# A change to a kernel

A Trainium2 kernel in raw Bass. Each change is traced through the code before it is run; then its result is given, and at the end why.

## The inputs

From the reference program:

~~~python
D_MODEL = 1024
BATCH = 1
SEQ = 256
DEPTH = 2
N_MIXERS = 3
HEAD_DIM = 64
N_HEADS = D_MODEL // HEAD_DIM
D_FF = 2816
RMS_EPS = 1e-6
ROPE_THETA = 10000.0
BLOCK_Q = 128
NEG = -1e30
NSA_GROUPS = 4
NSA_REP = N_HEADS // NSA_GROUPS
NSA_CMP_LEN = 32
NSA_CMP_STRIDE = 16
NSA_CMP_HIDDEN = 2 * HEAD_DIM
NSA_SLC_LEN = 64
NSA_TOPK = 16
NSA_WINDOW = 512
NSA_SLC_QBLOCK = 32
NSA_FORCE_BONUS = 1e4
SWA_KV_HEADS = 2
SWA_REP = N_HEADS // SWA_KV_HEADS
SWA_WINDOW = 128
FOX_HEADS = N_HEADS
N_A = len(range(0, DEPTH, N_MIXERS))
N_B = len(range(1, DEPTH, N_MIXERS))
N_C = len(range(2, DEPTH, N_MIXERS))
Q_WIDTH = N_HEADS * HEAD_DIM
NSA_KV_WIDTH = 3 * 2 * NSA_GROUPS * HEAD_DIM
NSA_IN = Q_WIDTH + NSA_KV_WIDTH + 3 * N_HEADS
SWA_IN = Q_WIDTH + 2 * SWA_KV_HEADS * HEAD_DIM
FOX_IN = 3 * FOX_HEADS * HEAD_DIM + FOX_HEADS
DEPTH_2 = 1
ATTN_HEADS = 8
ATTN_WIDTH = D_MODEL // 2
ATTN_HEAD_DIM = ATTN_WIDTH // ATTN_HEADS
MLSTM_HEADS = 4
MLSTM_WIDTH = D_MODEL - ATTN_WIDTH
def setup_inputs(seed=0):
    out = dict(first_inputs(seed))
    for name, value in second_inputs(seed + 1).items():
        if name != "x":
            out[name + "_2"] = value
    for name, value in third_inputs(seed + 2).items():
        if name != "x":
            out[name + "_3"] = value
    return out
def setup_inputs(seed=0):
    import zlib
    import numpy as np
    out = dict(_drawn_inputs(seed))
    spreads = {}
    factors = {'nsa_ck_pe': 2.844,
     'norm_gains_3': 4.643,
     'gla_w_gate_up_3': 3.509,
     'gla_b_gate_3': 8.0,
     'gla_head_norm_3': 8.0}
    for name, (base, spread) in spreads.items():
        noise = np.random.default_rng([zlib.crc32(name.encode()), seed]).standard_normal(out[name].shape)
        drawn = base * np.exp(spread * noise) if base else spread * noise
        out[name] = jnp.asarray(drawn.astype(out[name].dtype))
    for name, factor in factors.items():
        out[name] = (out[name] * factor).astype(out[name].dtype)
    return out
~~~

## The kernel

This version passes the check below. Parts that the changes do not touch are left out, as marked.

~~~python
from contextlib import ExitStack
import numpy as np
import concourse.bass as bass
from concourse import mybir
from concourse.alu_op_type import AluOpType as ALU
F32 = mybir.dt.float32
F32R = mybir.dt.float32r
U32 = mybir.dt.uint32
ACT = mybir.ActivationFunctionType
AX = mybir.AxisListType
P = 128
TOKENS = 256
TT = TOKENS // P
D = 1024
KC = D // P
HEAD = 64
HEADS = D // HEAD
# ... lines 18 to 21 left out
BLK = 512
# ... lines 23 to 37 left out
def constant_table():
    i = np.arange(P)
    row, col = i[:, None], i[None, :]
# ... lines 41 to 55 left out
    tok = np.arange(TOKENS).reshape(TT, P).T[:, :, None]
# ... lines 57 to 91 left out
def part_of(n):
    return slice(n * BLK, (n + 1) * BLK)
class Signal:
    def __init__(self, sem):
        self.sem, self.planned = sem, 0
    def plan(self, n):
        base = self.planned
        self.planned += n
        return base
def wait_all(eng, pairs):
    for sem, value in pairs:
        if value > 0:
            eng.wait_ge(sem, value)
class Core:
# ... lines 106 to 109 left out
        def sig(name):
            return Signal(ctx.enter_context(nc.semaphore(name)))
        def split(name, *shape):
            return ctx.enter_context(nc.sbuf_tensor(name, [P, *shape], F32R))
        self.sb, self.sig = sb, sig
# ... lines 115 to 118 left out
        self.feat_hi = split("feat_hi", KC, TOKENS)
        self.feat_lo = split("feat_lo", KC, TOKENS)
        self.in_hi = split("in_hi", RING, UNIT)
        self.in_lo = split("in_lo", RING, UNIT)
# ... lines 123 to 128 left out
        at = nc.sbuf_base
        self.proj = sb("proj", TT, PROJ_COLS)
# ... lines 131 to 137 left out
        at = nc.sbuf_base
        self.arena = sb("arena", ARENA)
# ... lines 140 to 146 left out
        at = nc.sbuf_base - 4 * 2 * KC * TOKENS
        self.before_r = placed("before_r", at, F32R, 2, P)
        self.ident_r = placed("ident_r", at + 4 * 2 * P, F32R, P)
        self.feat2_hi = placed("feat2_hi", at, F32R, KC, TOKENS)
        self.feat2_lo = placed("feat2_lo", at + 4 * KC * TOKENS, F32R, KC, TOKENS)
        self.duo = [ctx.enter_context(nc.psum_tensor(f"duo{i}", [P, 2, 512], F32)) for i in range(4)]
        self.bank = [self.duo[i // 2][:, i % 2, :] for i in range(8)]
# ... lines 154 to 164 left out
        self.turn_hi = sig("turn_hi")
        self.turn_lo = sig("turn_lo")
# ... lines 167 to 175 left out
        self.acc_read_act = sig("acc_read_act")
        self.acc_read_dve = sig("acc_read_dve")
# ... lines 178 to 194 left out
        self.turned = sig("turned")
# ... lines 196 to 202 left out
    def c(self, name, lo=0, hi=None):
        at, n = CONST_COLS[name]
        return self.const[:, at + lo:at + (n if hi is None else hi)]
    def stat(self, name, lo=0, n=TT):
        at = STAT_AT[name] + lo
# ... lines 208 to 210 left out
    def col(self, name, chunk, n=1):
        at, _ = COL_AT[name]
        return self.cols[:, at + chunk:at + chunk + n]
    def dve_link(self, dve, ins):
        self.dve_n += 1
        ins.then_inc(self.dve_step.sem, 1)
        dve.wait_ge(self.dve_step.sem, self.dve_n)
# ... lines 218 to 224 left out
        pool.wait_ge(self.pool_step.sem, self.pool_n)
class Stage:
    def __init__(self, core, before):
        self.k, self.before = core, before.done if before else []
        self.feeds = before
        self.done = self.before
# ... lines 231 to 236 stand in the diff
        pass
    def vector(self, dve):
        pass
    def gpsimd(self, pool):
        pass
    def sync(self, sp):
        pass
def split_hi(k, act, landed, used, hi_ready, raw, hi, g, m, n):
    s = g % RING
    act.wait_ge(landed[s].sem, m * (16 // RING) + 16 * (g // RING + 1))
    if not isinstance(m, int) or g + m >= RING:
        act.wait_ge(used.sem, m + g - RING + 1)
    act.copy(hi[:, s, 0:n], raw[:, s, 0:n]).then_inc(hi_ready.sem, 1)
def split_lo(k, dve, hi_ready, lo_ready, raw, hi, lo, g, m, n):
    s = g % RING
    dve.wait_ge(hi_ready.sem, m + g + 1)
    dve.tensor_tensor(lo[:, s, 0:n], raw[:, s, 0:n], hi[:, s, 0:n].bitcast(F32), ALU.subtract).then_inc(lo_ready.sem, 1)
def in_hi(k, act, g, m=0):
    split_hi(k, act, k.in_landed, k.in_used, k.in_hi_ready, k.ring_in, k.in_hi, g, m, UNIT)
def in_lo(k, dve, g, m=0):
    split_lo(k, dve, k.in_hi_ready, k.in_lo_ready, k.ring_in, k.in_hi, k.in_lo, g, m, UNIT)
def in_lo_half(k, dve, g, half):
# ... lines 259 to 262 left out
    ins = dve.tensor_tensor(k.in_lo[:, s, part], k.ring_in[:, s, part], k.in_hi[:, s, part].bitcast(F32), ALU.subtract)
# ... lines 264 to 266 left out
    def __init__(self, core, before):
        super().__init__(core, before)
        self.u0 = core.in_units
        self.done = []
    def scalar(self, act):
        for i in range(RING):
            in_hi(self.k, act, self.u0 + i)
    def vector(self, dve):
        for i in range(RING):
            in_lo(self.k, dve, self.u0 + i)
class Load(Stage):
    EARLY = P + TOKENS
    early_hi, early_lo = 0, 0
    def __init__(self, core, before=None):
        super().__init__(core, before)
        core.ident_landed.plan(32)
        core.consts_landed.plan(16)
        for half in core.x_landed:
            half.plan(16)
        self.done = [(core.ident_landed.sem, 32)]
# ... lines 287 to 304 left out
    def sync(self, sp):
# ... lines 306 to 309 left out
        for n in range(2):
            sp.dma_start(k.x[:, :, part_of(n)], k.dram["x"].rearrange("(t p) d -> p t d", p=P)[:, :, part_of(n)]).then_inc(k.x_landed[n].sem, 16)
class ConstWait(Stage):
    def __init__(self, core, before):
        super().__init__(core, before)
# ... lines 315 to 318 left out
    def scalar(self, act):
        self._wait(act)
    def vector(self, dve):
        self._wait(dve)
    def gpsimd(self, pool):
        self._wait(pool)
class Store(Stage):
    def __init__(self, core, before):
        super().__init__(core, before)
        self.stored = core.sig("stored")
    def sync(self, sp):
        k = self.k
        out = k.dram["out"].rearrange("(t p) d -> p t d", p=P)
        for i, (t, n) in enumerate(REGIONS):
            self.feeds.wait_x(sp, i + 1)
            sp.dma_start(out[:, t, part_of(n)], k.x[:, t, part_of(n)]).then_inc(self.stored.sem, 16)
        sp.wait_ge(self.stored.sem, 16 * len(REGIONS))
class Turn(Stage):
    def __init__(self, core, before, src, dst, chunks, scale=None, shift=None):
        super().__init__(core, before)
        self.src, self.dst, self.chunks, self.scale, self.shift = src, dst, chunks, scale, shift
        assert chunks % 2 == 0
        self.banks = chunks // 2
        self.t0 = core.turned.plan(self.banks)
        self.a0 = core.turn_read_act.plan((self.banks + 1) // 2)
        self.d0 = core.turn_read_dve.plan(self.banks // 2)
        self.done = [(core.turn_read_act.sem, self.a0 + (self.banks + 1) // 2),
                     (core.turn_read_dve.sem, self.d0 + self.banks // 2)]
    def tensor(self, pe):
        k = self.k
        wait_all(pe, self.before)
        for b in range(self.banks):
            if b >= 4:
                if b % 2 == 0:
                    pe.wait_ge(k.turn_read_act.sem, self.a0 + b // 2 - 1)
                else:
                    pe.wait_ge(k.turn_read_dve.sem, self.d0 + b // 2 - 1)
# ... lines 356 to 359 left out
            last.then_inc(k.turned.sem, 1)
    def _read(self, eng, is_act, b):
# ... lines 362 to 365 left out
        for j in range(2):
            c = 2 * b + j
            out, src = self.dst[:, c, :], k.bank[b % 4][:, j * TOKENS:(j + 1) * TOKENS]
# ... lines 369 to 378 left out
    def scalar(self, act):
        wait_all(act, self.before)
        for b in range(0, self.banks, 2):
            act.wait_ge(self.k.turned.sem, self.t0 + b + 1)
            self._read(act, True, b).then_inc(self.k.turn_read_act.sem, 1)
    def vector(self, dve):
        wait_all(dve, self.before)
        for b in range(1, self.banks, 2):
            dve.wait_ge(self.k.turned.sem, self.t0 + b + 1)
            self._read(dve, False, b).then_inc(self.k.turn_read_dve.sem, 1)
def feat_wait(pe, stage, c):
    each = stage.feeds.feat_each
    if each and c % each == 0:
        pe.wait_ge(stage.k.turn_lo.sem, stage.feeds.l0 + c // each + 1)
class Feed(Stage):
    def __init__(self, core, before, gain, after_ffn, for_silu=False, for_relu=False):
        super().__init__(core, before)
# ... lines 396 to 401 stand in the diff
        self.s0, self.q0 = core.squares_ready.plan(1), core.squares_dve_ready.plan(1)
        self.r0 = core.rstd_ready.plan(1)
        self.hr0 = core.half_rstd_ready.plan(int(for_silu))
        self.e0 = core.eps_scaled.plan(int(for_relu))
        self.done = [(core.turn_lo.sem, self.l0 + KC)]
    def home(self, c):
        k = self.k
        if self.after_ffn:
            return k.bank[4 + c][:, 0:TOKENS] if c < 4 else k.bank[c - 4][:, 0:TOKENS]
        return k.bank[c % 4][:, (c // 4) * TOKENS:(c // 4 + 1) * TOKENS]
    def turn(self, pe, half):
        k = self.k
        self.feeds.wait_x(pe, 2 * (half + 1))
        for c in range(4 * half, 4 * half + 4):
            if half and not self.after_ffn:
                pe.wait_ge(k.turn_lo.sem, self.l0 + c - 3)
            for t in range(TT):
                last = pe.transpose(self.home(c)[:, t * P:(t + 1) * P], k.x[:, t, c * P:(c + 1) * P], k.c("ident"))
            last.then_inc(k.turned.sem, 1)
    def hi(self, act, c):
        k = self.k
        act.wait_ge(k.turned.sem, self.t0 + c + 1)
        act.activation(self.feat_hi[:, c, :], self.home(c), ACT.Copy, scale=k.col(self.gain, c)).then_inc(k.turn_hi.sem, 1)
    def lo(self, dve, c):
        k = self.k
        dve.wait_ge(k.turn_hi.sem, self.h0 + c + 1)
        dve.scalar_tensor_tensor(self.feat_lo[:, c, :], self.home(c), k.col(self.gain, c), self.feat_hi[:, c, :].bitcast(F32),
                                 ALU.mult, ALU.subtract).then_inc(k.turn_lo.sem, 1)
    def scalar(self, act):
        k = self.k
        for c in range(self.feeds.early_hi, 4):
            self.hi(act, c)
        self.feeds.late_hi(act)
        for c in range(4, KC):
            self.hi(act, c)
        self.feeds.wait_x(act, 3)
        act.activation(k.y[:, 0, :], k.x[:, 0, :], ACT.Square, accum_out=k.stat("squares", 0, 1)).then_inc(k.squares_ready.sem, 1)
    def vector(self, dve):
        k = self.k
        for c in range(self.feeds.early_lo, KC):
            self.lo(dve, c)
        self.feeds.late_lo(dve)
        self.feeds.wait_x(dve, 4)
        dve.tensor_tensor_reduce(k.y[:, 1, :], k.x[:, 1, :], k.x[:, 1, :], 1.0, 0.0,
                                 ALU.mult, ALU.add, k.stat("squares", 1, 1)).then_inc(k.squares_dve_ready.sem, 1)
    def gpsimd(self, pool):
# ... lines 448 to 451 left out
        pool.tensor_tensor(k.stat("rstd"), k.stat("mean"), k.minus_half[:, 0:TT], ALU.pow).then_inc(k.rstd_ready.sem, 1)
        if self.for_silu:
            pool.wait_ge(k.rstd_ready.sem, self.r0 + 1)
            pool.tensor_scalar(k.stat("half_rstd"), k.stat("rstd"), 0.5, 0.0, ALU.mult, ALU.add).then_inc(k.half_rstd_ready.sem, 1)
# ... lines 456 to 458 left out
    def wait_rstd(self, eng):
        eng.wait_ge(self.k.rstd_ready.sem, self.r0 + 1)
    def rstd(self, t):
        return self.k.stat("rstd", t, 1)
class FeatTurn(Stage):
    def __init__(self, core, before, src, scale=None, shift=None):
        super().__init__(core, before)
        self.src, self.scale, self.shift = src, scale, shift
        self.banks = KC // 2
        self.feat_each = 2
        self.t0, self.h0, self.l0 = core.turned.plan(self.banks), core.turn_hi.plan(self.banks), core.turn_lo.plan(self.banks)
        self.done = [(core.turn_lo.sem, self.l0 + self.banks)]
    def tensor(self, pe):
        k = self.k
        wait_all(pe, self.before)
        for b in range(self.banks):
# ... lines 475 to 477 left out
            last.then_inc(k.turned.sem, 1)
    def scalar(self, act):
        k = self.k
        wait_all(act, self.before)
        for b in range(self.banks):
# ... lines 483 to 485 left out
            else:
                for c in (2 * b, 2 * b + 1):
                    out, src = k.feat_hi[:, c, :], k.bank[b][:, (c % 2) * TOKENS:(c % 2 + 1) * TOKENS]
# ... lines 489 to 493 left out
    def vector(self, dve):
        k = self.k
        wait_all(dve, self.before)
        for b in range(self.banks):
# ... lines 498 to 501 left out
            else:
                for c in (2 * b, 2 * b + 1):
                    out, src = k.feat_lo[:, c, :], k.bank[b][:, (c % 2) * TOKENS:(c % 2 + 1) * TOKENS]
# ... lines 505 to 512 left out
def feat_from(k, dve, value, lo_chunk, hi_chunk):
    hi, lo = k.feat_hi[:, lo_chunk:hi_chunk, :], k.feat_lo[:, lo_chunk:hi_chunk, :]
    k.dve_link(dve, dve.tensor_copy(hi, value))
    return dve.tensor_tensor(lo, value, hi.bitcast(F32), ALU.subtract)
class Rstd(Stage):
    def __init__(self, core, before, src, groups, width, out=None, row=None, row_home=None):
        super().__init__(core, before)
        self.row_home = row_home
        self.src, self.groups, self.width, self.out = src, groups, width, out
# ... lines 522 to 527 left out
        self.done = [(core.normed_dve.sem, self.n0 + groups)]
# ... lines 529 to 560 left out
    def vector(self, dve):
# ... lines 562 to 569 left out
        for g in range(self.groups):
            rstd = k.small[:, 16 + g:17 + g]
# ... lines 572 to 588 left out
        self.m0, self.f0 = core.mean_ready.plan(1), core.factor_ready.plan(1)
        self.l0 = core.row_landed.plan(16)
        self.x0 = core.x_ready.plan(4)
        self.done = [(core.x_ready.sem, self.x0 + 4)]
# ... lines 593 to 650 left out
class FeedForward(Stage):
    early_hi, early_lo = 0, 2
    def __init__(self, core, before, w_in, w_down, silu, how, free, last=False, gate=None):
        super().__init__(core, before)
        self.last, self.free, self.gate = last, free, gate
        self.w_in, self.w_down, self.silu, self.how = core.dram[w_in], core.dram[w_down], silu, how
# ... lines 657 to 660 left out
        self.feat_hi, self.feat_lo = (before.feat_hi, before.feat_lo) if isinstance(before, Feed) else (core.feat_hi, core.feat_lo)
        self.late_scale = silu and isinstance(before, Feed)
        self.u0, self.w0 = core.in_units, core.down_units
# ... lines 664 to 677 left out
    def acc(self, t, n):
        return self.k.bank[t * 2 + n][:]
# ... lines 680 to 718 left out
        hi, lo = k.in_hi[:, s, w], k.in_lo[:, s, w]
# ... lines 720 to 816 left out
    def _units(self, eng, split_in, split_down, use, after_two=None):
# ... lines 818 to 832 left out
    def scalar(self, act):
        k = self.k
        wait_all(act, self.free)
        self._units(act, in_hi, self._down_hi, self._activate, self.gate.scalar if self.gate else None)
        if self.how != "norm":
            in_hi(k, act, self.late)
    def _multiply(self, dve, m, j):
        k, n = self.k, TOKENS if self.silu else 2 * TOKENS
        up, whole, hi = k.bank[4 + j][:, 512 - n:512], k.act[:, j, 0:n], k.hid_hi[:, j, 0:n]
        if self.late_scale:
# ... lines 843 to 845 left out
            dve.wait_ge(k.in_used.sem, m + (self.u0 + j + 1))
# ... lines 847 to 854 left out
        dve.tensor_tensor(k.hid_lo[:, j, 0:n], whole, hi.bitcast(F32), ALU.subtract).then_inc(k.hid_ready.sem, 1)
    def _diagonals(self, dve):
        k = self.k
        self.feeds.wait_rstd(dve)
        for t in range(TT):
            dve.tensor_scalar(self.diagonal[:, t, :], k.c("ident"), self.feeds.rstd(t), None, ALU.mult).then_inc(k.diagonal_ready.sem, 1)
    def _residual(self, dve, i):
        k, (t, n) = self.k, REGIONS[i]
        x, acc = k.x[:, t, part_of(n)], self.acc(t, n)
# ... lines 864 to 869 left out
    def vector(self, dve):
# ... lines 871 to 875 left out
        if self.how == "half_rstd":
            dve.wait_ge(k.half_rstd_ready.sem, self.feeds.hr0 + 1)
        else:
            self.gate.wait_row(dve)
# ... lines 880 to 884 left out
                    self.follow.lo(dve, c)
            self._residual(dve, i)
        if not self.follow:
            in_lo(k, dve, self.late)
def gated_add(k, dve, acc, t, n):
    part = part_of(n)
    k.dve_link(dve, dve.tensor_tensor(k.y[:, t, part], acc, k.row[:, part], ALU.mult))
# ... lines 892 to 917 stand in the diff
    def wait_acc(self, eng, t, b):
        if t == 0:
            eng.wait_ge(self.k.acc_ready.sem, self.ar0 + b + 1)
        else:
            eng.wait_ge(self.k.in_used.sem, self.u0 + 2 * b + 2)
    def wait_region(self, eng, i):
        t, n = REGIONS[i]
# ... lines 925 to 927 left out
    def late_hi(self, act):
        in_hi(self.k, act, self.late)
    def late_lo(self, dve):
        in_lo(self.k, dve, self.late)
    def sync(self, sp):
        k = self.k
        for b, (lo, hi) in enumerate(self.blocks):
            for h in range(2):
                g = self.u0 + 2 * b + h
                s = g % RING
                if g >= RING:
                    sp.wait_ge(k.in_lo_ready.sem, g - RING + 1)
                sp.dma_start(k.ring_in[:, s, :].rearrange("p (c n) -> p c n", c=4)[:, :, 0:hi - lo],
                             self.w[h * BLK:(h + 1) * BLK, lo:hi].rearrange("(c p) n -> p c n", p=P)).then_inc(k.in_landed[s].sem, 16)
    def tensor(self, pe):
        k = self.k
        if not self.feeds.feat_each:
# ... lines 945 to 952 stand in the diff
                pe.wait_ge(k.in_lo_ready.sem, g + 1)
                w_hi = k.in_hi[:, s, :].rearrange("p (c n) -> p c n", c=4)[:, :, 0:hi - lo]
                w_lo = k.in_lo[:, s, :].rearrange("p (c n) -> p c n", c=4)[:, :, 0:hi - lo]
                for t in range(TT):
                    out = self.acc(t, b)
                    for c in range(4):
# ... lines 959 to 976 stand in the diff
                self.gate.tensor(pe)
    def scalar(self, act):
        k = self.k
        scale = self.feeds if isinstance(self.feeds, Feed) else None
        if not isinstance(self.feeds, Feed):
            wait_all(act, self.before)
        for b, (lo, hi) in enumerate(self.blocks):
            if b == 1 and self.how == "add" and self.follow:
                for c in range(self.early_hi):
                    self.follow.hi(act, c)
            in_hi(k, act, self.u0 + 2 * b + 2)
            if self.how == "store":
# ... lines 989 to 991 left out
                out = self.dst[:, 0, lo:hi]
# ... lines 993 to 996 left out
                last.then_inc(k.acc_read_act.sem, 1)
# ... lines 998 to 1012 left out
    def vector(self, dve):
        k = self.k
        scale = self.feeds if isinstance(self.feeds, Feed) else None
# ... lines 1016 to 1019 left out
        for b, (lo, hi) in enumerate(self.blocks):
# ... lines 1021 to 1024 left out
            if self.how == "store":
# ... lines 1026 to 1033 left out
                last.then_inc(k.acc_read_dve.sem, 1)
# ... lines 1035 to 1054 left out
        self.done = [(core.rope_done.sem, self.r0 + self.dsts)]
# ... lines 1056 to 1064 left out
        for t, at, q, _, heads in self._views():
# ... lines 1066 to 1073 left out
        for t, at, q, _, heads in self._views():
# ... lines 1075 to 1078 left out
        for t, at, q, dsts, heads in self._views():
# ... lines 1080 to 1083 left out
    def __init__(self, q, k, v, gate=None):
        self.q, self.k, self.v, self.gate = q, k, v, gate
class Attention(Stage):
    def __init__(self, core, before, groups, mask, at, out, sinks=None, opener=None):
# ... lines 1088 to 1104 left out
        self.done = [(k.att_out.sem, self.out0 + len(groups))]
# ... lines 1106 to 1109 left out
        bank = k.bank[j % 2]
# ... lines 1111 to 1125 left out
        bank = k.bank[4 + g % 2]
# ... lines 1127 to 1131 left out
        pT, lo = self.pT[j % 2], slot * HEAD
# ... lines 1133 to 1151 left out
        for t, lo, hi in ((0, 0, P), (1, P, 3 * P)):
# ... lines 1153 to 1155 left out
        scale = HEAD ** -0.5
# ... lines 1157 to 1188 left out
        scale = HEAD ** -0.5
# ... lines 1190 to 1208 left out
class StickBreaking(Stage):
# ... lines 1210 to 1221 left out
        self.feat_each = 1
        self.z0, self.ab0, self.lg0 = k.sb_scored.plan(n), k.sb_abs.plan(n), k.sb_logs.plan(n)
        self.sp0, self.sum0, self.w0 = k.sb_softplus.plan(n), k.sb_sums.plan(n), k.sb_weights.plan(n)
        self.pv0, self.h0, self.l0 = k.sb_valued.plan(n), k.turn_hi.plan(n), k.turn_lo.plan(n)
        self.c0 = k.sb_consts.plan(2)
        self.done = [(k.turn_lo.sem, self.l0 + n)]
# ... lines 1228 to 1231 left out
        bank = [k.bank[2 * (i % 3) + odd] for odd in range(2)]
# ... lines 1233 to 1252 left out
        bank, w = k.bank[6 + i % 2], self.w[i % 2]
# ... lines 1254 to 1259 left out
    def tensor(self, pe):
# ... lines 1261 to 1263 left out
        for step in range(n + 2):
# ... lines 1265 to 1271 left out
            if step >= 2:
                pe.wait_ge(k.sb_weights.sem, self.w0 + step - 1)
                if step >= 4:
                    pe.wait_ge(k.turn_lo.sem, self.l0 + step - 3)
                self._values(pe, step - 2)
    def scalar(self, act):
        k, n = self.k, self.n
        wait_all(act, self.before)
        act.copy(k.ident_r[:], k.c("ident")).then_inc(k.sb_consts.sem, 1)
        act.copy(k.before_r[:], k.c("beforeadd").unsqueeze(1).broadcast_to([P, 2, P])).then_inc(k.sb_consts.sem, 1)
        act.preload_act_table_set("natural_log_exp_and_others")
        for step in range(n + 3):
# ... lines 1284 to 1289 left out
            if step >= 3:
                i = step - 3
                act.wait_ge(k.sb_valued.sem, self.pv0 + i + 1)
                act.copy(k.feat_hi[:, i, :], k.bank[6 + i % 2][:, 0:TOKENS]).then_inc(k.turn_hi.sem, 1)
# ... lines 1294 to 1298 left out
    def vector(self, dve):
        k, n = self.k, self.n
        wait_all(dve, self.before)
        for step in range(n + 3):
# ... lines 1303 to 1308 left out
            if step < n:
                dve.wait_ge(k.sb_scored.sem, self.z0 + step + 1)
                if step >= 2:
                    dve.wait_ge(k.sb_softplus.sem, self.sp0 + step - 1)
                dve.tensor_scalar(self.e[step % 2].bitcast(U32), self._pair(step).bitcast(U32), 0x7FFFFFFF, None, ALU.bitwise_and).then_inc(k.sb_abs.sem, 1)
            if step >= 3:
                i = step - 3
# ... lines 1316 to 1341 stand in the diff
        self.out, self.a, self.b, self.silu = out, a, b, silu
        self.s0 = core.silu_ready.plan(TT if silu else 0)
        self.d0 = core.product_done.plan(TT)
        self.done = [(core.product_done.sem, self.d0 + TT)]
    def scalar(self, act):
        if self.silu:
            wait_all(act, self.before)
            for t in range(TT):
                act.activation(self.a(t), self.a(t), ACT.Silu).then_inc(self.k.silu_ready.sem, 1)
    def vector(self, dve):
        wait_all(dve, self.before)
        for t in range(TT):
            if self.silu:
                dve.wait_ge(self.k.silu_ready.sem, self.s0 + t + 1)
            dve.tensor_tensor(self.out(t), self.a(t), self.b(t), ALU.mult).then_inc(self.k.product_done.sem, 1)
def heads_view(k, at, chunks):
    return k.arena[:, at:at + chunks * TOKENS].rearrange("p (c n) -> p c n", c=chunks)
def o_to_x(core, before, w_out, how):
    turn = FeatTurn(core, before, lambda t, c: core.y[:, t, c * P:(c + 1) * P])
    return [turn, Linear(core, turn, w_out, how)]
def stick_breaking(core, before, w_qkv, w_o):
    k = core
    proj = Linear(k, before, w_qkv, "store", dst=k.proj)
    qk = heads_view(k, 0, 16)
    turn = Turn(k, proj, lambda t, c: k.proj[:, t, c * P:(c + 1) * P], qk, 16,
                scale=lambda c: HEAD ** -0.5 if c < KC else 1.0)
    rows = lambda h: slice((h % 2) * HEAD, (h % 2 + 1) * HEAD)
    att = StickBreaking(k, turn, lambda h: qk[rows(h), h // 2, :], lambda h: qk[rows(h), KC + h // 2, :],
                        lambda h, t: k.proj[:, t, 2 * D + h * HEAD:2 * D + (h + 1) * HEAD], 16 * TOKENS)
# ... lines 1371 to 1382 stand in the diff
    sinks = Sinks(k, proj, 18000)
    kd = k.arena[:, 10000:10000 + 512].rearrange("p (t g two d) -> p t g two d", t=TT, g=2, two=2)
    view = lambda lo, n: (lambda t: k.proj[:, t, lo:lo + n * HEAD].rearrange("p (n d) -> p n d", d=HEAD))
    rope = Rope(k, sinks, [(view(0, 16), [view(0, 16)], 16),
                           (view(D, 2), [lambda t: kd[:, t, :, 0, :], lambda t: kd[:, t, :, 1, :]], 2)], 11000)
    qk = heads_view(k, 0, 10)
    turn = Turn(k, rope, lambda t, c: k.proj[:, t, c * P:(c + 1) * P] if c < KC
                else kd[:, t, c - KC, :, :].rearrange("p two d -> p (two d)"), qk, 10)
    rows = lambda h: slice((h % 2) * HEAD, (h % 2 + 1) * HEAD)
    def job(h):
        g = h // 8
        return Job(lambda t: qk[rows(h), h // 2, t * P:(t + 1) * P], lambda lo, hi: qk[rows(h), KC + g, lo:hi],
                   lambda t: k.proj[:, t, D + 128 + g * HEAD:D + 128 + (g + 1) * HEAD])
    att = Attention(k, turn, [[(s, job(4 * g + s)) for s in range(4)] for g in range(4)], "window", 2560, k.y,
                    sinks=lambda j, neg: sinks.minus(j) if neg else sinks.plain(j))
    return [proj, sinks, rope, turn, att] + o_to_x(k, att, "swa_w_out", "add")
class Sinks(Stage):
    def __init__(self, core, before, at):
        super().__init__(core, before)
        self.s = core.arena[:, at:at + 32]
        self.l0 = core.row_landed.plan(16)
        self.n0 = core.sinks_ready.plan(1)
        self.done = self.before + [(core.sinks_ready.sem, self.n0 + 1)]
# ... lines 1406 to 1409 left out
    def gpsimd(self, pool):
# ... lines 1411 to 1413 left out
        pool.wait_ge(k.row_landed.sem, self.l0 + 16)
        pool.tensor_scalar(self.s[:, 16:32], self.s[:, 0:16], -1.0, None, ALU.mult).then_inc(k.sinks_ready.sem, 1)
def more_signals(k):
# ... lines 1417 to 1445 left out
    k.cmp_keys = k.sig("cmp_keys")
    k.cmp_keys_read = k.sig("cmp_keys_read")
    k.cmp_scored = k.sig("cmp_scored")
    k.cmp_probs_in = k.sig("cmp_probs_in")
    k.cmp_probs = k.sig("cmp_probs")
    k.cmp_turned = k.sig("cmp_turned")
# ... lines 1452 to 1458 stand in the diff
class Gates(Stage):
    def __init__(self, core, before, at):
        super().__init__(core, before)
        self.g = core.arena[:, at:at + TT * 48].rearrange("p (t n) -> p t n", t=TT)
        self.e0 = core.gate_exp.plan(1)
        self.d0 = core.gates_ready.plan(1)
        self.done = self.before + [(core.gates_ready.sem, self.d0 + 1)]
    def scalar(self, act):
        wait_all(act, self.before)
        act.activation(self.g[:], self.k.proj[:, :, 2560:2608], ACT.Exp, scale=-1.0).then_inc(self.k.gate_exp.sem, 1)
    def vector(self, dve):
        k = self.k
        dve.wait_ge(k.gate_exp.sem, self.e0 + 1)
        k.dve_link(dve, dve.tensor_scalar(self.g[:], self.g[:], 1.0, None, ALU.add))
        dve.reciprocal(self.g[:], self.g[:]).then_inc(k.gates_ready.sem, 1)
class Compress(Stage):
    def __init__(self, core, before, q, kT, vT, gates, at):
# ... lines 1476 to 1494 left out
        self.turned = self.w1[0].rearrange("p l h -> p (l h)")[:, 0:8 * P].rearrange("p (t g n) -> p t g n", t=TT, g=4)
# ... lines 1496 to 1508 left out
        self.done = [(k.cmp_turned_read.sem, self.tr0 + 2)]
# ... lines 1510 to 1552 left out
    def scalar(self, act):
        k = self.k
        wait_all(act, self.before)
        act.wait_ge(k.cmp_gelu.sem, self.gelu0 + 1)
        act.activation(self.hid[2], self.hid[1], ACT.Exp, scale=-2.0 * float(np.sqrt(2.0 / np.pi))).then_inc(k.cmp_act.sem, 1)
        act.wait_ge(k.cmp_probs_in.sem, self.pi0 + 1)
        act.activation(self.s, self.s, ACT.Exp).then_inc(k.cmp_act.sem, 1)
    def vector(self, dve):
        k, n = self.k, CMP_N
        wait_all(dve, self.before)
        for i, src in enumerate((self.kT, self.vT)):
# ... lines 1564 to 1590 left out
        half = HEADS // 2 * n
        for t in range(TT):
            for odd in range(2):
                mask = k.c("cmpadd", t * n, (t + 1) * n).unsqueeze(1).broadcast_to([P, HEADS // 2, n])
                src = k.bank[4 + odd][:, t * half:(t + 1) * half].rearrange("p (h n) -> p h n", n=n)
                ins = dve.scalar_tensor_tensor(s3[:, t * HEADS + odd:(t + 1) * HEADS:2, :], src, HEAD ** -0.5, mask, ALU.mult, ALU.add)
# ... lines 1597 to 1604 left out
        for t in range(TT):
            ok = k.c("cmp01", t * n, (t + 1) * n).unsqueeze(1).broadcast_to([P, HEADS, n])
            v = s3[:, t * HEADS:(t + 1) * HEADS, :]
            ins = dve.tensor_tensor(v, v, ok, ALU.mult)
# ... lines 1609 to 1621 left out
def nsa(core, before, spread):
    k = core
    proj = Linear(k, before, "nsa_w_in", "store", dst=k.proj, spread=spread)
# ... lines 1625 to 1633 left out
    T = heads_view(k, 0, 24)
    turn = Turn(k, twice, lambda t, c: k.proj[:, t, c * P:(c + 1) * P] if c < KC
# ... lines 1636 to 1638 left out
    at = 6144 + 4096 + 256 + 2048 + 480 + 2 + 60 + 1024 + 1024 + 480 + 128
# ... lines 1640 to 1648 left out
    def __init__(self, core, before, src, dst):
        super().__init__(core, before)
        self.src, self.dst = src, dst
        self.d0 = core.copies_done.plan(4)
        self.done = self.before + [(core.copies_done.sem, self.d0 + 4)]
    def scalar(self, act):
        wait_all(act, self.before)
        for t in range(TT):
            for i in range(2):
                act.copy(self.dst(t, i), self.src(t)).then_inc(self.k.copies_done.sem, 1)
# ... lines 1659 to 1668 left out
        self.spread = k.sig("mod_spread")
# ... lines 1670 to 1676 left out
    def __init__(self, core, before, mod, branch):
        super().__init__(core, before)
        self.mod, self.branch = mod, branch
        self.l0 = mod.loads
        mod.loads += 27
        self.s0 = mod.summed.plan(1)
# ... lines 1683 to 1716 left out
class ModSpread:
    def __init__(self, core, mod, branch, gain):
        self.k, self.mod, self.branch, self.gain = core, mod, branch, gain
        self.p0 = mod.spread.plan(1)
        mod.kept.plan(3)
# ... lines 1722 to 1732 left out
    def scalar(self, act):
        k, mod, b = self.k, self.mod, self.branch
        act.wait_ge(mod.spread.sem, b + 1)
        r = slice(32 * b, 32 * b + 1)
        half = 1.0 if b == 1 else 0.5
        for n in range(2):
            act.activation(mod.gate_rows[r, n * BLK:(n + 1) * BLK], k.bank[1 + n][r, :], ACT.Copy, bias=half, scale=half).then_inc(mod.kept.sem, 1)
    def vector(self, dve):
        k, mod, b = self.k, self.mod, self.branch
        dve.wait_ge(mod.spread.sem, b + 1)
        dve.tensor_copy(mod.columns[:, 3 * b, :], k.bank[0][:, 0:KC])
        dve.scalar_tensor_tensor(mod.columns[:, 3 * b + 1, :], k.bank[0][:, KC:2 * KC], 1.0, k.col(self.gain, 0, KC),
                                 ALU.add, ALU.mult).then_inc(mod.kept.sem, 1)
class GateRow:
    def __init__(self, core, mod, branch, banks):
        self.k, self.mod, self.branch, self.banks = core, mod, branch, banks
        self.p0 = core.gate_spread.plan(1)
        self.d0 = core.gate_row.plan(2)
# ... lines 1751 to 1757 left out
    def scalar(self, act):
        k = self.k
        act.wait_ge(k.gate_spread.sem, self.p0 + 1)
        for n in range(2):
            act.copy(k.row[:, n * BLK:(n + 1) * BLK], k.bank[self.banks[n]][:]).then_inc(k.gate_row.sem, 1)
    def wait_row(self, eng):
        eng.wait_ge(self.k.gate_row.sem, self.d0 + 2)
class Mlstm(Stage):
# ... lines 1766 to 1778 left out
        self.conv = take(4 * n).rearrange("p (c n) -> p c n", c=4)
# ... lines 1780 to 1794 left out
        self.gated = k.sig("m_gated").sem
# ... lines 1796 to 1808 left out
        self.rstd = k.sig("m_rstd").sem
        self.mean = k.sig("m_mean").sem
        self.done = [(self.normed, 1)]
# ... lines 1812 to 1821 left out
    def tensor(self, pe):
# ... lines 1823 to 1847 left out
        for h in range(4):
            if h:
                pe.wait_ge(self.weighted, h)
            spread = k.c("rowsel", h * P, (h + 1) * P)[0:4, :]
# ... lines 1852 to 1886 left out
    def vector(self, dve):
# ... lines 1888 to 1893 left out
        for tap, back in ((2, 1), (1, 2), (0, 3)):
            for c in range(4):
                acc = self.conv[:, c, back:n]
# ... lines 1897 to 1961 left out
    def __init__(self, core, before, hT, conv, zT):
        super().__init__(core, before)
        self.aT, self.hT, self.conv, self.zT = hT[:, 0:4, :], hT[:, 4:8, :], conv, zT
        self.s0 = core.silu_ready.plan(1)
        self.d0 = core.product_done.plan(1)
        self.done = self.before + [(core.product_done.sem, self.d0 + 1)]
    def scalar(self, act):
        wait_all(act, self.before)
        act.activation(self.zT, self.zT, ACT.Silu).then_inc(self.k.silu_ready.sem, 1)
# ... lines 1971 to 1980 left out
def hybrid(core, before, spread, gate):
    k = core
    proj = Linear(k, before, "w_in_2", "store", dst=k.proj, spread=spread, gate=gate)
    T = heads_view(k, 0, 16)
    cols = [0, 128, 256, 384, 512, 640, 768, 896] + [1536 + i * P for i in range(8)]
    turn = Turn(k, proj, lambda t, c: k.proj[:, t, cols[c]:cols[c] + P], T, 16)
# ... lines 1987 to 1992 left out
    half = lambda g: k.y[:, g, 0:512]
    rs = Rstd(k, lstm, half, TT, 512, out=half)
    hT = heads_view(k, 0, KC)
    gain = lambda c: k.col("attn_norm_2", c) if c < 4 else k.col("mlstm_norm_2", c - 4)
    back = Turn(k, rs, lambda t, c: k.y[:, t, c * P:(c + 1) * P], hT, KC, scale=gain)
    out = MlstmOut(k, back, hT, lstm.conv, T[:, 12:16, :])
    last = Linear(k, out, "w_out_2", "row")
    last.row_from = gate
# ... lines 2001 to 2014 left out
        self.gate = take(4 * n).rearrange("p (h n) -> p h n", h=4)
# ... lines 2016 to 2028 left out
        self.gated = k.sig("g_gated").sem
# ... lines 2030 to 2041 left out
        self.done = [(self.out_read, 4)]
# ... lines 2043 to 2098 left out
        k.act_link(act, act.activation(e, e, ACT.Exp, scale=-1.0))
# ... lines 2100 to 2152 left out
def gla(core, before):
    k = core
    proj = Linear(k, before, "gla_w_in_3", "store", dst=k.proj)
    T = heads_view(k, 0, 8)
    turn = Turn(k, proj, lambda t, c: k.proj[:, t, c * P:(c + 1) * P], T, 8, scale=lambda c: P ** -0.5 if c < 4 else 1.0)
# ... lines 2158 to 2160 left out
    prod = Product(k, rs, lambda t: k.y[:, t, :], lambda t: k.proj[:, t, 2 * D:3 * D], lambda t: k.y[:, t, :], silu=True)
    back = FeatTurn(k, prod, lambda t, c: k.y[:, t, c * P:(c + 1) * P], scale=lambda c: k.col("gla_head_norm_3", c))
    return [proj, turn, att, rs, prod, back, Linear(k, back, "gla_w_o_3", "norm")]
def network(core):
# ... lines 2165 to 2168 left out
    def glu(plan, name, free, after_ffn, norm, part=None):
        feed = Feed(k, plan[-1], norm, after_ffn, for_silu=True)
# ... lines 2171 to 2178 left out
    for l, mixer in enumerate((nsa, swa)):
# ... lines 2180 to 2182 left out
        feed = Feed(k, plan[-2] if l == 0 else plan[-1], f"mix_norm{l}", True)
# ... lines 2184 to 2187 left out
    gate = [GateRow(k, mod, 0, (6, 7)), GateRow(k, mod, 1, (0, 1)), GateRow(k, mod, 2, (6, 7))]
# ... lines 2189 to 2199 left out
    for i in range(4):
        feed = Feed(k, plan[-1], f"norm_gains_3_{i}0", True)
# ... lines 2202 to 2206 left out
        feed = Feed(k, plan[-1], f"norm_gains_3_{i}2", False, for_relu=True)
# ... lines 2208 to 2305 left out
~~~

## The check

Each version is built for the chip and then run in the instruction-level simulator with its race detector on. The run must end, and the outputs must be finite and agree with the reference within bounds. A version can fail by a data race, a semaphore race, a deadlock, NaN or inf, wrong values, a read of memory that it has not written, or a refusal by the build. The simulator fills memory that was never written with NaN and refuses most reads of bytes that still belong to an earlier tile. The race detector takes semaphore waits and drains, with what follows from them, as order. Queue order serves between TensorE's matmuls and transposes, except in the row-tile case below; on another engine it does not order a compute instruction's write after an earlier compute instruction's read, whatever the distance. It also counts as data races, when nothing orders them, two engines on one PSUM bank and 32-partition quadrant, reads included; two matmuls from different row tiles of one tiling mode into one bank and quadrant; and two Pool instructions in which different Q7 cores both read or both write the same 16 partitions, the cores being counted from each operand's start partition. A wait on an engine's compute instruction covers its earlier compute instructions. Most reads of SBUF or PSUM bytes last written under another tensor's name are refused, padding included.

## Change 1, to the kernel above

~~~diff
--- before.py
+++ after.py
@@ -231,6 +231,8 @@
         self.tile0_done = None
         self.follow = None
         self.feat_each = 0
+        self.turns_late = False
+        self.feat_hi, self.feat_lo = core.feat_hi, core.feat_lo
     def tensor(self, pe):
         pass
     def scalar(self, act):
@@ -396,6 +398,7 @@
         self.gain, self.after_ffn, self.for_silu, self.for_relu = gain, after_ffn, for_silu, for_relu
         before.follow = self
         self.feat_each = 1
+        self.turns_late = True
         spare = isinstance(before, Linear)
         self.feat_hi, self.feat_lo = (core.feat2_hi, core.feat2_lo) if spare else (core.feat_hi, core.feat_lo)
         self.t0, self.h0, self.l0 = core.turned.plan(KC), core.turn_hi.plan(KC), core.turn_lo.plan(KC)
@@ -892,26 +895,35 @@
     return dve.tensor_tensor(k.x[:, t, part], k.x[:, t, part], k.y[:, t, part], ALU.add)
 class Linear(Stage):
     early_hi, early_lo = 4, 4
-    def __init__(self, core, before, w, how, dst=None, spread=None, gate=None):
+    def __init__(self, core, before, w, how, dst=None, spread=None, gate=None, order=None):
         super().__init__(core, before)
+        self.feat_hi, self.feat_lo = before.feat_hi, before.feat_lo
         self.w, self.how, self.dst, self.spread, self.gate = core.dram[w], how, dst, spread, gate
         n = self.w.shape[1]
-        self.blocks = [(lo, min(lo + BLK, n)) for lo in range(0, n, BLK)]
+        self.blocks = [(lo, min(lo + BLK, n)) for lo in order or range(0, n, BLK)]
         nb = len(self.blocks)
         self.u0 = core.in_units
         core.in_units += 2 * nb
         self.late = self.u0 + 2 * nb + 1
         self.ar0 = core.acc_ready.plan(nb)
         if how == "store":
-            self.ra0 = core.acc_read_act.plan(nb)
-            self.rd0 = core.acc_read_dve.plan(nb)
-            self.done = [(core.acc_read_act.sem, self.ra0 + nb), (core.acc_read_dve.sem, self.rd0 + nb)]
+            self.ra0, self.rd0 = core.acc_read_act.planned, core.acc_read_dve.planned
+            self.plan_reads(nb)
+            self.done = [(core.acc_read_act.sem, core.acc_read_act.planned), (core.acc_read_dve.sem, core.acc_read_dve.planned)]
         else:
             assert nb == 2
             if how != "norm":
                 self.x0 = core.x_ready.plan(4)
                 self.done = [(core.x_ready.sem, self.x0 + 4)]
                 self.tile0_done = [(core.x_ready.sem, self.x0 + 3)]
+    def plan_reads(self, nb):
+        self.k.acc_read_act.plan(nb)
+        self.k.acc_read_dve.plan(nb)
+    def wait_read(self, pe, b):
+        pe.wait_ge(self.k.acc_read_act.sem, self.ra0 + b + 1)
+        pe.wait_ge(self.k.acc_read_dve.sem, self.rd0 + b + 1)
+    def mid(self, pe, b):
+        pass
     def acc(self, t, b):
         lo, hi = self.blocks[b]
         return self.k.bank[4 + (b % 2) * 2 + t][:, 0:hi - lo]
@@ -945,8 +957,7 @@
             wait_all(pe, self.before)
         for b, (lo, hi) in enumerate(self.blocks):
             if b >= 2:
-                pe.wait_ge(k.acc_read_act.sem, self.ra0 + b - 1)
-                pe.wait_ge(k.acc_read_dve.sem, self.rd0 + b - 1)
+                self.wait_read(pe, b - 2)
             for h in range(2):
                 g = self.u0 + 2 * b + h
                 s = g % RING
@@ -959,18 +970,20 @@
                         if b == 0 and t == 0:
                             feat_wait(pe, self, 4 * h + c)
                         tok = slice(t * P, (t + 1) * P)
-                        f_hi, f_lo = k.feat_hi[:, 4 * h + c, tok], k.feat_lo[:, 4 * h + c, tok]
+                        f_hi, f_lo = self.feat_hi[:, 4 * h + c, tok], self.feat_lo[:, 4 * h + c, tok]
                         pe.matmul(out, f_hi, w_hi[:, c, :], start=(h == 0 and c == 0), stop=False)
                         pe.matmul(out, f_hi, w_lo[:, c, :], start=False, stop=False)
                         last = pe.matmul(out, f_lo, w_hi[:, c, :], start=False, stop=(h == 1 and c == 3))
                     if h == 1 and t == 0:
                         last.then_inc(k.acc_ready.sem, 1)
                     if h == 0 and t == 0:
-                        if b == 0 and isinstance(self.feeds, Feed):
+                        if b == 0 and self.feeds.turns_late:
                             self.feeds.turn(pe, 1)
                         if b == 1 and self.how == "add" and self.follow:
                             self.follow.turn(pe, 0)
                 last.then_inc(k.in_used.sem, 1)
+                if h == 0:
+                    self.mid(pe, b)
             if b == 0 and self.spread:
                 self.spread.tensor(pe)
             if b == 2 and self.gate:
@@ -1316,26 +1329,126 @@
                 dve.wait_ge(k.turn_hi.sem, self.h0 + i + 1)
                 dve.tensor_tensor(k.feat_lo[:, i, :], k.bank[6 + i % 2][:, 0:TOKENS], k.feat_hi[:, i, :].bitcast(F32),
                                   ALU.subtract).then_inc(k.turn_lo.sem, 1)
-class ShortConv(Stage):
-    def __init__(self, core, before, bT, hT, at):
+class ConvIn(Linear):
+    ORDER = [D, 2 * D, D + BLK, 2 * D + BLK, 0, BLK]
+    def __init__(self, core, before, w):
+        super().__init__(core, before, w, "store", dst=core.proj, order=self.ORDER)
+        k = core
+        self.taps = k.arena[:, 0:KC * TOKENS].rearrange("p (c n) -> p c n", c=KC)
+        self.t0, self.h0, self.l0 = k.turned.plan(2 * KC), k.turn_hi.plan(KC), k.turn_lo.plan(KC)
+        self.f0, self.p0, self.g0 = k.conv_first.plan(KC), k.conv_tap.plan(2 * KC), k.conv_gated.plan(KC)
+    def plan_reads(self, nb):
+        self.k.acc_read_act.plan(4)
+        self.k.acc_read_dve.plan(8)
+    def wait_read(self, pe, b):
+        k = self.k
+        pe.wait_ge(k.acc_read_act.sem, self.ra0 + (1, 1, 2, 2)[b])
+        pe.wait_ge(k.acc_read_dve.sem, self.rd0 + (1, 3, 4, 6)[b])
+    def home(self, c):
+        return self.k.bank[c // 2][:, c % 2 * TOKENS:(c % 2 + 1) * TOKENS]
+    def mid(self, pe, b):
+        k = self.k
+        if b in (2, 4):
+            half = b // 4
+            pe.wait_ge(k.acc_read_dve.sem, self.rd0 + 3 * half + 3)
+            self.turn_half(pe, half, lambda t, c: k.y[:, t, c * P:(c + 1) * P])
+        if b == 5:
+            pe.wait_ge(k.conv_tap.sem, self.p0 + KC)
+            pe.wait_ge(k.acc_read_act.sem, self.ra0 + 3)
+            pe.wait_ge(k.acc_read_dve.sem, self.rd0 + 7)
+            self.turn_half(pe, 0, lambda t, c: k.proj[:, t, c * P:(c + 1) * P])
+    def turn_half(self, pe, half, src):
+        for c in range(4 * half, 4 * half + 4):
+            for t in range(TT):
+                last = pe.transpose(self.home(c)[:, t * P:(t + 1) * P], src(t, c), self.k.c("ident"))
+            last.then_inc(self.k.turned.sem, 1)
+    def turn_last(self, pe):
+        k = self.k
+        pe.wait_ge(k.conv_tap.sem, self.p0 + 2 * KC)
+        pe.wait_ge(k.acc_read_act.sem, self.ra0 + 4)
+        pe.wait_ge(k.acc_read_dve.sem, self.rd0 + 8)
+        self.turn_half(pe, 1, lambda t, c: k.proj[:, t, c * P:(c + 1) * P])
+    def scalar(self, act):
+        k = self.k
+        for b, (lo, hi) in enumerate(self.blocks):
+            in_hi(k, act, self.u0 + 2 * b + 2)
+            if b not in (1, 3):
+                if b == 0:
+                    self.feeds.wait_rstd(act)
+                self.wait_acc(act, 0, b)
+                act.activation(self.dst[:, 0, lo:hi], self.acc(0, b), ACT.Copy, scale=self.feeds.rstd(0)).then_inc(k.acc_read_act.sem, 1)
+            in_hi(k, act, self.u0 + 2 * b + 3)
+            if b in (2, 4):
+                self._first_taps(act, b // 4)
+        self.feature_hi(act, 0)
+    def _first_taps(self, act, half):
+        k = self.k
+        for c in range(4 * half, 4 * half + 4):
+            act.wait_ge(k.turned.sem, self.t0 + c + 1)
+            act.activation(self.taps[:, c, :], self.home(c), ACT.Copy, scale=k.col("conv_w_3_2", c)).then_inc(k.conv_first.sem, 1)
+    def feature_hi(self, act, half):
+        k = self.k
+        for c in range(4 * half, 4 * half + 4):
+            act.wait_ge(k.conv_gated.sem, self.g0 + c + 1)
+            act.copy(k.feat2_hi[:, c, :], self.taps[:, c, :]).then_inc(k.turn_hi.sem, 1)
+    def vector(self, dve):
+        k = self.k
+        for b, (lo, hi) in enumerate(self.blocks):
+            in_lo(k, dve, self.u0 + 2 * b + 2)
+            if b == 0:
+                self.feeds.wait_rstd(dve)
+            if b in (1, 3):
+                half = b // 2
+                dve.wait_ge(k.acc_read_act.sem, self.ra0 + half + 1)
+                dve.wait_ge(k.acc_read_dve.sem, self.rd0 + 3 * half + 1)
+                for t in range(TT):
+                    self.wait_acc(dve, t, b)
+                    dve.scalar_tensor_tensor(k.y[:, t, part_of(half)], self.acc(t, b), self.feeds.rstd(t), self.dst[:, t, lo - D:hi - D],
+                                             ALU.mult, ALU.mult).then_inc(k.acc_read_dve.sem, 1)
+            else:
+                self.wait_acc(dve, 1, b)
+                dve.tensor_scalar(self.dst[:, 1, lo:hi], self.acc(1, b), self.feeds.rstd(1), None, ALU.mult).then_inc(k.acc_read_dve.sem, 1)
+            in_lo(k, dve, self.u0 + 2 * b + 3)
+            if b in (2, 4):
+                self._later_taps(dve, b // 4)
+        self.feature_lo(dve, 0)
+    def _later_taps(self, dve, half):
+        k, n = self.k, TOKENS
+        for tap, back in ((1, 1), (0, 2)):
+            for c in range(4 * half, 4 * half + 4):
+                if tap:
+                    dve.wait_ge(k.conv_first.sem, self.f0 + c + 1)
+                else:
+                    dve.wait_ge(k.conv_tap.sem, self.p0 + KC * half + c % 4 + 1)
+                out = self.taps[:, c, back:n]
+                dve.scalar_tensor_tensor(out, self.home(c)[:, 0:n - back], k.col(f"conv_w_3_{tap}", c), out,
+                                         ALU.mult, ALU.add).then_inc(k.conv_tap.sem, 1)
+    def feature_lo(self, dve, half):
+        k = self.k
+        gated = lambda c: self.taps[:, c, :]
+        mine = range(4 * half, 4 * half + 4)
+        dve.wait_ge(k.conv_tap.sem, self.p0 + KC * (half + 1))
+        for i in range(5):
+            if i < 4:
+                c = mine[i]
+                dve.wait_ge(k.turned.sem, self.t0 + KC + c + 1)
+                dve.tensor_tensor(gated(c), gated(c), self.home(c), ALU.mult).then_inc(k.conv_gated.sem, 1)
+            if i:
+                c = mine[i - 1]
+                dve.wait_ge(k.turn_hi.sem, self.h0 + c + 1)
+                dve.tensor_tensor(k.feat2_lo[:, c, :], gated(c), k.feat2_hi[:, c, :].bitcast(F32), ALU.subtract).then_inc(k.turn_lo.sem, 1)
+class ConvFeed(Stage):
+    def __init__(self, core, before):
         super().__init__(core, before)
-        self.bT, self.hT = bT, hT
-        self.acc = core.arena[:, at:at + KC * TOKENS].rearrange("p (c n) -> p c n", c=KC)
-        self.d0 = core.conv_done.plan(1)
-        self.done = [(core.conv_done.sem, self.d0 + 1)]
+        self.feat_each, self.turns_late, self.l0 = 1, True, before.l0
+        self.feat_hi, self.feat_lo = core.feat2_hi, core.feat2_lo
+        self.done = [(core.turn_lo.sem, self.l0 + KC)]
+    def turn(self, pe, half):
+        self.feeds.turn_last(pe)
+    def scalar(self, act):
+        self.feeds.feature_hi(act, 1)
     def vector(self, dve):
-        k, n = self.k, TOKENS
-        wait_all(dve, self.before)
-        for c in range(KC):
-            last = dve.tensor_scalar(self.acc[:, c, :], self.hT[:, c, :], k.col("conv_w_3_2", c), None, ALU.mult)
-        k.dve_link(dve, last)
-        for tap, back in ((1, 1), (0, 2)):
-            for c in range(KC):
-                acc = self.acc[:, c, back:n]
-                last = dve.scalar_tensor_tensor(acc, self.hT[:, c, 0:n - back], k.col(f"conv_w_3_{tap}", c), acc, ALU.mult, ALU.add)
-            k.dve_link(dve, last)
-        k.dve_link(dve, dve.tensor_tensor(self.acc[:], self.acc[:], self.bT, ALU.mult))
-        feat_from(k, dve, self.acc[:], 0, KC).then_inc(k.conv_done.sem, 1)
+        self.feeds.feature_lo(dve, 1)
 class Product(Stage):
     def __init__(self, core, before, out, a, b, silu=False):
         super().__init__(core, before)
@@ -1371,12 +1484,9 @@
     return [proj, turn, att, Linear(k, att, w_o, "norm")]
 def short_conv(core, before):
     k = core
-    proj = Linear(k, before, "conv_w_in_3", "store", dst=k.proj)
-    prod = Product(k, proj, lambda t: k.y[:, t, :], lambda t: k.proj[:, t, D:2 * D], lambda t: k.proj[:, t, 2 * D:3 * D])
-    bh = heads_view(k, 0, 16)
-    turn = Turn(k, prod, lambda t, c: k.proj[:, t, c * P:(c + 1) * P] if c < KC else k.y[:, t, (c - KC) * P:(c - KC + 1) * P], bh, 16)
-    conv = ShortConv(k, turn, bh[:, 0:KC, :], bh[:, KC:16, :], 16 * TOKENS)
-    return [proj, prod, turn, conv, Linear(k, conv, "conv_w_out_3", "norm")]
+    proj = ConvIn(k, before, "conv_w_in_3")
+    feed = ConvFeed(k, proj)
+    return [proj, feed, Linear(k, feed, "conv_w_out_3", "norm")]
 def swa(core, before, spread):
     k = core
     proj = Linear(k, before, "swa_w_in", "store", dst=k.proj, spread=spread)
@@ -1452,7 +1562,9 @@
     k.cmp_turned_read = k.sig("cmp_turned_read")
     k.gate_spread = k.sig("gate_spread")
     k.gate_row = k.sig("gate_row")
-    k.conv_done = k.sig("conv_done")
+    k.conv_first = k.sig("conv_first")
+    k.conv_tap = k.sig("conv_tap")
+    k.conv_gated = k.sig("conv_gated")
     k.silu_ready = k.sig("silu_ready")
     k.product_done = k.sig("product_done")
     k.sinks_ready = k.sig("sinks_ready")
~~~

### Trace

**Step 1, the hunks.**
- `Stage` gains `turns_late`, `feat_hi`, `feat_lo`. `Feed` sets `turns_late = True`.
- `Linear` gains `order`, takes features from `before`, and gets the hooks `plan_reads`, `wait_read` and `mid`. `mid` runs after the h == 0 unit.
- `ConvIn` replaces the projection. It touches `proj`, `y`, `arena[0:2048]` as `taps`, `feat2_hi/lo`, PSUM banks 0 to 3 through `home`, and `conv_first`, `conv_tap`, `conv_gated`, `turned`, `turn_hi`, `turn_lo`.
- `ConvFeed` replaces `ShortConv`; `short_conv` returns three stages. `conv_done` gives way to three semaphores.

**Step 2, block order and data.** `ORDER` is 1024, 2048, 1536, 2560, 0, 512. At b=1, `lo - D` is 1024, so the product takes proj 1024:1536. At b=3 it is 1536. `part_of(0)` and `part_of(1)` are the matching halves of `y`. `Linear.sync` walks the same `self.blocks`, so the weights arrive in this order. The indices are right.

**Step 3, read counts.** ACT increments `acc_read_act` at b=0, 2, 4, 5, giving 1, 2, 3, 4. DVE increments by 1, 2, 1, 2, 1, 1, giving 1, 3, 4, 6, 7, 8. The tuples `(1, 1, 2, 2)` and `(1, 3, 4, 6)` name the states after b=0..3, and `plan(4)`, `plan(8)` match. At b=1 DVE waits for act 1 and dve 1; at b=3 for act 2 and dve 4. Both cover the two token tiles of the multiplied block.

**Step 4, does `y` meet the squares?** `Feed` writes `y[:, 0]` on ACT and `y[:, 1]` on DVE. DVE calls `wait_rstd` at b=0, before it writes `y` at b=1. The Pool lines that would wait for both squares are left out, so this rests on them. `mid(2)` waits for dve 3 and `mid(4)` for dve 6, so the transposes of `y` follow its writes.

**Step 5, deadlock?** `RING` is in left-out lines. The startup conversion of `range(RING)` units, followed by `u0 + 2b + 2`, fits 2. At b=2, PE finishes h=0, increments `in_used`, then waits for DVE's b=1 products. Those need only block 1's matmuls. At b=5, `mid` needs `conv_tap` 8, which is half 0's two taps of four chunks, plus act 3 and dve 7 from b=4. None depends on b=5 h=1. In the output Linear, `turns_late` calls `ConvFeed.turn`, then `turn_last`, waiting for `conv_tap` 16, act 4, dve 8, all produced in `ConvIn`. ACT issues `feature_hi(act, 1)` before the output Linear's wait for `turn_lo`. No cycle appears.

**Step 6, PE against ACT on a bank in half 0.** `home(c)` is `k.bank[c // 2]`, so chunks 0 and 1 share bank 0, and 2 and 3 share bank 1. PE increments `turned` after chunk 0 and then writes chunk 1 into bank 0. Can ACT read chunk 0 meanwhile? Before `_first_taps` at b=2, ACT runs `in_hi(u0 + 7)`, which with RING 2 waits for `in_used >= u0 + 6`. That increment comes after b=2 h=1, thus after all four chunks. This pair is ordered, and b=4 goes likewise with `u0 + 11`.

**Step 7, ACT against DVE on the same bank.** ACT runs `act.activation(self.taps[:, c, :], self.home(c), ...)` for c=0, 1, 2, 3, incrementing `conv_first` after each. DVE, for tap 1 and c=0, has `dve.wait_ge(k.conv_first.sem, self.f0 + c + 1)`, meaning one completion. It then reads `self.home(0)[:, 0:255]`, bank 0.

ACT's next instruction reads `home(1)`, which is bank 0 columns 256:512, over the same 128 partitions. ACT waits only for `turned >= t0 + 2`, already met. Does anything else order the two? DVE's preceding `in_lo(u0 + 7)` waits for `in_hi_ready`, raised by ACT before its first tap, so it orders nothing here. ACT waits for no DVE increment between its four taps.

So ACT's read of chunk 1 and DVE's read of chunk 0 are unordered in one bank and quadrant. The Trainium skill's page on PSUM, Partial Sum Buffer, says that ScalarE and VectorE reading one bank and quadrant together collide even at disjoint columns, and the check counts reads. The same happens with chunks 2 and 3 in bank 1, and in half 1 with banks 2 and 3.

**Step 8, the gating reads.** For half 0, DVE's `in_lo(u0 + 13)` transitively needs `in_used >= u0 + 12`, after the whole of b=5, so the transposes from `mid(5)` are complete. For half 1 there is no such cover. In `turn_last`, PE writes chunk 4 into bank 2, increments `turned` to t0+13, then writes chunk 5 into bank 2. DVE waits for `self.t0 + KC + c + 1`, t0+13 for c=4, and reads `home(4)` in bank 2. Its only other wait is `conv_tap` 16, which PE has itself waited for. PE does not wait for DVE before chunk 5. This is a second unordered pair, a PE write against a DVE read. Chunks 6 and 7 in bank 3 repeat it.

**Step 9, overwriting the tap inputs.** `mid(5)` rewrites banks 0 and 1 after `conv_tap >= p0 + 8`. Each tap 1 waited for its ACT copy and each tap 0 for its tap 1, so every half 0 reader is finished. `turn_last` with 16 covers half 1. These hold.

**Step 10, features and taps.** ACT writes all 256 columns of each `taps` chunk before DVE reads it, through the arena view. Tap 0 waits for `conv_tap` at `KC * half + c % 4 + 1`, the tap 1 instruction of the same chunk. `feat2_hi` waits for `conv_gated`, and `feat2_lo` for `turn_hi`. The output Linear reads `self.feat_hi`, inherited from `ConvFeed` as feat2, chunk by chunk with `feat_wait`. Names and counts agree, and all the values would be right.

**Step 11, weighing.** Arithmetic, counts and progress hold. Two bank conflicts stand without an ordering wait: ACT with DVE in `_first_taps` and `_later_taps`, and PE with DVE in `turn_last`. The first is met earlier. The expected failure is a PSUM data race in bank 0 during the third projection block's taps.

Verdict before the run: it fails with a data race (chance of passing: 4 in 100).

### Result

The version failed with a data race.

~~~text
PsumBankConflict: PSUM bank conflict (core 0): DVE READ(duo0) and the earlier Activation READ(duo0) both use PSUM bank 0, partitions 0-31, and nothing orders them: the earlier instruction is Activation instruction #960 and engine DVE is only synchronized with Activation instructions through #959.
Prior Instruction I-10272 : ACT Activation wait:S[turned]>=131 out=[dt.float32@arena_set+256:[[18432, 128], [1, 256]]] in=[dt.float32@duo0_set+256:[[1024, 128], [1, 256]], 0, dt.float32@cols_set+185:[[244, 128], [1, 1]], 0] func=ActivationFunctionType.Copy  update:S[conv_first]++1
Current Instruction I-13438 : DVE TensorScalarPtr wait:S[conv_first]>=1 out=[dt.float32@arena_set+1:[[18432, 128], [1, 255]]] in=[dt.float32@duo0_set:[[1024, 128], [1, 255]], dt.float32@cols_set+176:[[244, 128], [1, 1]], dt.float32@arena_set+1:[[18432, 128], [1, 255]]] op0=AluOpType.mult reverse0=False op1=AluOpType.add reverse1=False apply_transpose=False is_tensor_scalar_addr=False is_scalar_tensor_tensor=True is_tensor_tensor_scan=False negate_second_output=False  update:S[conv_tap]++1
~~~

## Trying a fix

Step 7 found it: Activation #960 reads chunk 1 at `duo0_set+256` while DVE, released by `conv_first>=1`, reads chunk 0. DVE must wait for both chunks sharing a bank, keeping ACT free-running. Step 8's `turned` wait in `feature_lo` needs the same rounding.

~~~diff
--- before.py
+++ after.py
@@ -1418,5 +1418,5 @@
             for c in range(4 * half, 4 * half + 4):
                 if tap:
-                    dve.wait_ge(k.conv_first.sem, self.f0 + c + 1)
+                    dve.wait_ge(k.conv_first.sem, self.f0 + (c | 1) + 1)
                 else:
                     dve.wait_ge(k.conv_tap.sem, self.p0 + KC * half + c % 4 + 1)
@@ -1432,5 +1432,5 @@
             if i < 4:
                 c = mine[i]
-                dve.wait_ge(k.turned.sem, self.t0 + KC + c + 1)
+                dve.wait_ge(k.turned.sem, self.t0 + KC + (c | 1) + 1)
                 dve.tensor_tensor(gated(c), gated(c), self.home(c), ALU.mult).then_inc(k.conv_gated.sem, 1)
             if i:
~~~

DVE now enters a bank only after ACT's last first-tap read, or PE's last gating transpose, in it. Both producers issue each pair without waiting for DVE in between, so no cycle arises, and the highest targets, `f0 + 8` and `t0 + 16`, stay within the plans. The remaining risk is a fault hidden behind the first, likely in left-out stages that reuse `arena` or the `feat2` bytes; the printed waits make that unlikely. Chance of passing: 87 in 100.

The patched version passed the check.

The run confirms that the two bank-wide waits pass together; neither hunk was run alone, and the patched version was not run on a chip. The patch cures the fault. It gives up overlap inside a bank: DVE's tap 1 of an even chunk no longer runs beside ACT's copy of the odd one, nor the half 1 gating of chunks 4 and 6 beside the transposes of 5 and 7.

## Why change 1 failed

The rule is stated by the message and the check: two engines on one PSUM bank and quadrant need an order between them, reads included. Before the change `Turn` raised `turned` once per bank and gave even banks to ACT and odd banks to DVE; `ShortConv` then worked on the SBUF copies `bh`, so no bank was handed on between chunks.

Step 8's pair falls under the same rule, but the failing run stopped before it, so no run shows it.

A chip would be harmed too when the accesses overlap: the Trainium skill's PSUM page reports `PSUM_COLLISION` for ScalarE and VectorE reads even at disjoint columns, mostly with wrong data in the readers. This kernel on a chip: not run.

The trace in hindsight. The trace's forecast was right, and for the reported cause; step 7 decided it. Recounted and holding: step 3's `acc_read_dve` counts 1, 3, 4, 6, 7, 8, and step 8's `turned` at t0+13.

Step 4 rested on the left-out `gpsimd` lines; steps 5, 6 and 8 rested in part on RING being 2, which is not printed. The patched version supports the trace's conclusions on progress and values in the simulator. Step 8's second pair stood in the failing code, and the patched version removes it by waiting for t0+14 at chunk 4.

To carry over. When work is split into chunks that share a PSUM bank and handed from engine to engine per chunk, check that the accesses of the two engines to one bank and 32-partition quadrant are ordered, reads included and whatever the columns: either the handoff waits for the producer's last access there, or the producer waits for the consumer before its next one.
